# A change to a kernel

A Trainium2 kernel in raw Bass. Each change is traced through the code before it is run; then its result is given, and at the end why.

## The inputs

From the reference program:

~~~python
D_MODEL = 1024
BATCH = 1
SEQ = 256
DEPTH = 2
N_EVEN = (DEPTH + 1) // 2
N_ODD = DEPTH // 2
DN_ALPHA = (2.0 * DEPTH) ** 0.25
DN_BETA = (8.0 * DEPTH) ** -0.25
LN_EPS = 1e-5
NEG = -1e30
Q_BLOCK = 128
GM_WIDTH = D_MODEL // 2
GM_GROUPS = 4
GM_GROUP_DIM = GM_WIDTH // GM_GROUPS
GM_CHUNK = 128
MLA_HEADS = 8
MLA_NOPE = 64
MLA_ROPE = 32
MLA_V = 64
MLA_Q_RANK = D_MODEL // 4
MLA_KV_RANK = D_MODEL // 8
ROPE_BASE = 10000.0
AB_IN = 2 * GM_WIDTH + MLA_Q_RANK + MLA_KV_RANK + MLA_ROPE
AB_MIX = GM_WIDTH + MLA_HEADS * MLA_V
AB_SPLITS = (GM_WIDTH, 2 * GM_WIDTH, 2 * GM_WIDTH + MLA_Q_RANK,
             2 * GM_WIDTH + MLA_Q_RANK + MLA_KV_RANK)
NSA_HEADS = 16
NSA_GROUPS = 2
NSA_HPG = NSA_HEADS // NSA_GROUPS
NSA_DH = 64
NSA_CMP_LEN = 32
NSA_CMP_STRIDE = 16
NSA_CMP_HIDDEN = 256
NSA_SEL_LEN = 64
NSA_TOPK = 8
NSA_SEL_QBLOCK = 64
NSA_WINDOW = 512
NSA_BRANCHES = 3
NSA_KV = NSA_GROUPS * NSA_DH
C_MIX = NSA_HEADS * NSA_DH
NSA_FORCE = 1e4
MOE_GROUPS = 4
def setup_inputs(seed=0):
    out = dict(first_inputs(seed))
    for name, value in second_inputs(seed + 1).items():
        if name != "x":
            out[name + "_2"] = value
    return out
def setup_inputs(seed=0):
    import zlib
    import numpy as np
    out = dict(_drawn_inputs(seed))
    spreads = {}
    factors = {'ab_gm_ln_g': 2.713,
     'ab_gm_ln_b': 5.992,
     'ab_mla_q_norm': 4.85,
     'ab_mla_kv_norm': 3.336,
     'c_cmp_pos': 3.599,
     'c_gate_b': 4.971,
     'moe_b_rg': 4.641,
     'moe_b_re': 6.495,
     'q_gain_2': 8.0,
     'k_gain_2': 8.0,
     'conv_b_2': 3.816,
     'ln_g_2': 4.524,
     'ln_b_2': 5.206,
     'beta_attn_2': 5.353,
     'beta_conv_2': 5.39,
     'final_g_2': 2.839}
    for name, (base, spread) in spreads.items():
        noise = np.random.default_rng([zlib.crc32(name.encode()), seed]).standard_normal(out[name].shape)
        drawn = base * np.exp(spread * noise) if base else spread * noise
        out[name] = __import__('jax').numpy.asarray(drawn.astype(out[name].dtype))
    for name, factor in factors.items():
        out[name] = (out[name] * factor).astype(out[name].dtype)
    return out
~~~

## The kernel

This version passes the check below. Parts that the changes do not touch are left out, as marked.

~~~python
import math
from contextlib import ExitStack
import numpy as np
import concourse.bass as bass
from concourse import mybir
F32 = mybir.dt.float32
F32R = mybir.dt.float32r
BF16 = mybir.dt.bfloat16
U32 = mybir.dt.uint32
I32 = mybir.dt.int32
ALU = mybir.AluOpType
ACT = mybir.ActivationFunctionType
AX_X = mybir.AxisListType.X
P = 128
SEQ = 256
NT = SEQ // P
D = 1024
KD = D // P
CHUNK = 256
BANK = 512
UNIT = 1024
LOWEST = -3.0e38
NEG = -1e30
LN_EPS = 1e-5
RMS_EPS = 1e-6
DEPTH = 2
ALPHA = (2.0 * DEPTH) ** 0.25
GM_W, GM_G = 512, 4
Q_RANK, KV_RANK, ROPE = 256, 128, 32
MLA_H, NOPE, MLA_V = 8, 64, 64
MLA_D = NOPE + ROPE
NSA_H, NSA_G, DH = 16, 2, 64
CMP_LEN, CMP_STRIDE, CMP_HID = 32, 16, 256
N_CMP = SEQ // CMP_STRIDE - CMP_LEN // CMP_STRIDE + 1
MOE_G, MOE_E, MOE_HID = 4, 8, 256
N_EXP = MOE_G * MOE_E
Q_HEADS, KV_HEADS = 8, 2
QW, KVW, CONV_W, CONV_K = 512, 128, 512, 31
PEER_H, PEER_K, PEER_TOP = 8, 128, 16
STOP = None
class Program:
    def __init__(self, nc, ctx):
        self.nc, self.ctx = nc, ctx
        self.engine = {"tensor": nc.tensor, "vector": nc.vector, "scalar": nc.scalar,
                       "gpsimd": nc.gpsimd, "sync": nc.sync}
        self.done = {e: ctx.enter_context(nc.semaphore(f"{e}_done")) for e in self.engine}
        self.count = {e: 0 for e in self.engine}
        self.passed = {e: {} for e in self.engine}
    def wait(self, engine, tokens):
        for sem, value in tokens:
            if value > self.passed[engine].get(sem.name, 0):
                self.passed[engine][sem.name] = value
                self.engine[engine].wait_ge(sem, value)
    def op(self, engine, issue, *after):
        if engine != "tensor" and self.count[engine]:
            after += ((self.done[engine], self.count[engine]),)
        self.wait(engine, after)
        self.count[engine] += 1
        issue(self.engine[engine]).then_inc(self.done[engine], 1)
        return (self.done[engine], self.count[engine])
    def quiet(self, engine, issue, *after):
        self.wait(engine, after)
        issue(self.engine[engine])
    def dma(self, queue, dst, src, sem):
        self.engine[queue].dma_start(dst, src).then_inc(sem, 16)
    def latest(self, engine):
        return (self.done[engine], self.count[engine])
    def stage(self):
        tokens = [t for t in map(self.latest, ("tensor", "vector", "scalar", "gpsimd")) if t[1]]
        for e in ("tensor", "vector", "scalar", "gpsimd"):
            self.wait(e, tokens)
class Ring:
    def __init__(self, prog, name, queue, slots, width):
        self.prog, self.queue, self.n = prog, queue, slots
        self.buf = [prog.ctx.enter_context(prog.nc.sbuf_tensor(f"{name}{i}", [P, width], F32))
                    for i in range(slots)]
        self.sem = [prog.ctx.enter_context(prog.nc.semaphore(f"{name}_filled{i}"))
                    for i in range(slots)]
        self.fills = [0] * slots
        self.free = [()] * slots
        self.at = 0
    def load(self, *moves):
        s = self.at % self.n
        self.at += 1
        assert self.free[s] is not None, "the slot is in use"
        self.prog.wait(self.queue, self.free[s])
        self.free[s] = None
        for source, place in moves:
            self.fills[s] += 16
            self.prog.dma(self.queue, place(self.buf[s]), source, self.sem[s])
        return s, self.buf[s], (self.sem[s], self.fills[s])
    def release(self, s, *tokens):
        self.free[s] = tokens
def build(nc, A, out):
    with ExitStack() as ctx:
        _build(nc, ctx, A, out)
def _build(nc, ctx, A, out):
    p = Program(nc, ctx)
    def sb(name, shape, dt=F32):
        return ctx.enter_context(nc.sbuf_tensor(name, shape, dt))
    def PE(f, *after):
        return p.op("tensor", f, *after)
    def V(f, *after):
        return p.op("vector", f, *after)
    def S(f, *after):
        return p.op("scalar", f, *after)
    def G(f, *after):
        return p.op("gpsimd", f, *after)
    psum = [ctx.enter_context(nc.psum_tensor(f"bank{i}", [P, BANK], F32)) for i in range(8)]
    bank_free = [() for _ in range(8)]
    weights = Ring(p, "weight", "sync", 5, UNIT)
    vectors = Ring(p, "vector_param", "gpsimd", 2, D)
    def pair(name, shape):
        return sb(name + "_hi", shape, F32R)[:], sb(name + "_lo", shape, F32R)[:]
    SPLITS = 5
    splits = [pair(f"split{i}", [P, UNIT]) for i in range(SPLITS)]
    split_free = [() for _ in range(SPLITS)]
# ... lines 118 to 123 left out
    ones = sb("ones", [P, P])
    iota = sb("iota", [P, P])
    causal = sb("causal", [P, NT, SEQ])
    ARENA = 21376
    arena = sb("arena", [P, ARENA])
    top = [0]
    def fresh():
        p.stage()
        top[0] = 0
    def room(shape, parts=P, dt=F32):
        n = int(np.prod(shape))
        a = arena[0:parts, top[0]:top[0] + n]
        top[0] += n
        assert top[0] <= ARENA, top[0]
        if dt is BF16:
            a = a[:, 0:n // 2]
            top[0] -= n // 2
        if dt is not F32:
            a = a.bitcast(dt)
        if len(shape) == 2:
            a = a.rearrange("p (a b) -> p a b", a=shape[0])
        elif len(shape) == 3:
            a = a.rearrange("p (a b c) -> p a b c", a=shape[0], b=shape[1])
        elif len(shape) == 4:
            a = a.rearrange("p (a b c d) -> p a b c d", a=shape[0], b=shape[1], c=shape[2])
        return a
    def constant(name, tile):
        s = ctx.enter_context(nc.semaphore(f"{name}_loaded"))
        p.dma("scalar", tile, A[name], s)
        return (s, 16)
    t_ident = constant("c_ident", ident[:])
    t_iota = constant("c_iota", iota[:])
    t_causal = constant("c_causal", causal[:])
    t_ones = V(lambda e: e.memset(ones[:], 1.0))
    t_x = constant("x", x_rows[:])
    t_ctx = constant("ctx_2", ctx_rows[:])
    def bcast(ap, shape):
        return ap.broadcast_to(shape)
    def product(bank_ap, pairs, *after):
        for i, (lhsT, rhs, *tok) in enumerate(pairs):
            last = i == len(pairs) - 1
            f = lambda e, l=lhsT, r=rhs, a=(i == 0), z=last: e.matmul(bank_ap, l, r, start=a, stop=z)
            if last:
                return PE(f, *after, *tok)
            p.quiet("tensor", f, *after, *tok)
    def product3(bank_ap, pairs, *after):
        return product(bank_ap, [x for (l, r, *tok) in pairs for x in
                                 ((l[0], r[0], *tok), (l[0], r[1]), (l[1], r[0]))], *after)
    def at(parts, *index):
        return parts[0][index], parts[1][index]
    def split(parts, src, *after, engine=V):
        tok = S(lambda e: e.activation(parts[0], src, ACT.Copy), *after)
        return engine(lambda e: e.tensor_tensor(parts[1], src, parts[0].bitcast(F32), ALU.subtract), tok)
    announced, landed, ready = [], [], []
    def announce(*units):
        announced.extend(units)
    def shaped(buf, shape):
        n = int(np.prod(shape))
        return buf[:, 0:n] if len(shape) == 1 else buf[:, 0:n].rearrange("p (a b) -> p a b", a=shape[0])
    def feed():
        moved = True
        while moved:
            moved = False
# ... lines 187 to 191 left out
            if landed and split_free[i] is not None:
# ... lines 193 to 199 left out
                moved = True
    def take(shape, fed=True):
        if fed:
            feed()
        unit = ready.pop(0)
        assert list(unit[0][0].shape[1:]) == list(shape), (unit[0][0].shape, shape)
        return unit
    evac_turn = [0]
    def copy_out(dst, src, *after):
        evac_turn[0] += 1
        if evac_turn[0] % 2:
            return S(lambda e: e.activation(dst, src, ACT.Copy), *after)
        return V(lambda e: e.tensor_copy(dst, src), *after)
    def to_cols(dst, rows, n, banks, *after, evac=None):
        tokens = []
# ... lines 215 to 232 left out
    HK = KD // 2
    def announce_chunks(w, *chunks):
        for c0, cn in chunks:
            announce(*[(w[i * HK * P:(i + 1) * HK * P, c0:c0 + cn].rearrange("(k p) n -> p k n", p=P), (HK, cn))
                       for i in range(2)])
    def take_chunk(cn):
        units = [take((HK, cn)) for _ in range(2)]
        return (lambda k, cols: at(units[k // HK][0], slice(None), k % HK, cols),
                [u[1] for u in units], [u[2] for u in units])
    def release_splits(numbers, *tokens):
        for i in numbers:
            split_free[i] = tokens
    def project_rows(cols, cn, bank, *after):
        wt, numbers, tok = take_chunk(cn)
        for t in range(NT):
            o = psum[bank][:, t * CHUNK:t * CHUNK + cn]
            done = product3(o, [(at(cols, slice(None), k, slice(t * P, (t + 1) * P)), wt(k, slice(0, cn)))
                                for k in range(KD)], *after, *tok, *bank_free[bank])
        release_splits(numbers, done)
        return psum[bank][:].rearrange("p (t n) -> p t n", t=NT)[:, :, 0:cn], done
    def project_cols(cols, bank, *after):
        wt, numbers, tok = take_chunk(CHUNK)
        for j in range(2):
            o = psum[bank][:, j * SEQ:(j + 1) * SEQ]
            done = product3(o, [(wt(k, slice(j * P, (j + 1) * P)), at(cols, slice(None), k)) for k in range(KD)],
                            *after, *tok, *bank_free[bank])
        release_splits(numbers, done)
        return psum[bank][:].rearrange("p (j t) -> p j t", j=2), done
    def vector_row(*sources):
        at, moves = 0, []
        for v in sources:
            n = v.shape[0]
            moves.append((v.partition_broadcast(P), lambda b, a=at, n=n: b[:, a:a + n]))
            at += n
        return vectors.load(*moves)
    small = sb("small", [P, 128])
    small_at = [0]
    def tiny(n):
        if small_at[0] + n > 128:
            small_at[0] = 0
        a = small[:, small_at[0]:small_at[0] + n]
        small_at[0] += n
        return a
    def inv_root(dst, src, eps, *after):
        tok = V(lambda e: e.tensor_scalar(dst, src, eps, None, ALU.add), *after)
        tok = S(lambda e: e.activation(dst, dst, ACT.Sqrt), tok)
        return V(lambda e: e.reciprocal(dst, dst), tok)
    def normalise(dst, src, width, *after):
        n = -(-width // 512)
        w = width // n
        stats, mv, rstd = tiny(6 * n), tiny(2), tiny(1)
        for i in range(n):
            tok = V(lambda e, i=i: e.bn_stats(stats[:, 6 * i:6 * i + 6], src[:, w * i:w * (i + 1)]),
                    *after)
        tok = V(lambda e: e.bn_aggr(mv, stats), tok)
        tok = inv_root(rstd, mv[:, 1:2], LN_EPS, tok)
        return V(lambda e: e.tensor_scalar(dst, src, mv[:, 0:1], rstd, ALU.subtract, ALU.mult), tok)
    def rms_factor(src, width, scratch, eps, *after):
        ms, r = tiny(1), tiny(1)
        tok = V(lambda e: e.tensor_tensor_reduce(scratch, src, src, 1.0 / width, 0.0, ALU.mult,
                                                 ALU.add, ms), *after)
        return r, inv_root(r, ms, eps, tok)
    def affine_rows(rows, g, b, scratch_tok):
        sg, bg, tg = vector_row(g)
        sb_, bb, tb = vector_row(b)
        toks = []
        for t in range(NT):
            a = V(lambda e, t=t: e.tensor_tensor(rows[:, t, :], rows[:, t, :], bg[:, 0:g.shape[0]], ALU.mult),
                  scratch_tok[t], tg)
            toks.append(V(lambda e, t=t: e.tensor_tensor(rows[:, t, :], rows[:, t, :], bb[:, 0:g.shape[0]],
                                                         ALU.add), a, tb))
        vectors.release(sg, toks[-1])
        vectors.release(sb_, toks[-1])
        return toks
    def post_norm(g, b, residual_toks):
        toks = [normalise(x_rows[:, t, :], x_rows[:, t, :], D, residual_toks[t]) for t in range(NT)]
        return affine_rows(x_rows, g, b, toks)
    def add_scaled_residual(c0, cn, ps, done):
        return [V(lambda e, t=t: e.scalar_tensor_tensor(
            out=x_rows[:, t, c0:c0 + cn], in0=x_rows[:, t, c0:c0 + cn], scalar=ALPHA,
            in1=ps[:, t, :], op0=ALU.mult, op1=ALU.add), done) for t in range(NT)]
    def attention(tile, heads, nk, q_of, k_of, v_of, scale, mask, finish, bufs, *after):
        masked, prob, prob_t, neg_max, sums = bufs
        hg = BANK // nk
# ... lines 317 to 352 left out
        def flips(g):
            b = 2 + g % 2
            for i in range(4):
                tok = PE(lambda e, i=i: e.transpose(psum[b][:, i * P:(i + 1) * P],
                                                    prob[g % 3][:, i * P:(i + 1) * P], ident[:]),
                         *exp_tok[g], *bank_free[b])
            prob_free[g] = (tok,)
            tok = copy_out(prob_t[g % 3], psum[b][:], tok, *pt_free.get(g - 3, ()))
            bank_free[b] = (tok,)
            t_tok[g] = tok
        def values(g):
            for i in range(hg):
                h = order[g * hg + i]
                b = 4 + (h // 8) % 2
                o = psum[b][:, (h % 8) * DH:(h % 8 + 1) * DH]
                tok = product(o, [(prob_t[g % 3][:, (i * kt + j) * P:(i * kt + j + 1) * P], v_of(h, j))
                                  for j in range(kt)], t_tok[g], *bank_free[b])
                if (g * hg + i) % 8 == 7:
                    h -= h % 8
                    bank_free[b] = finish(h, psum[b][:].rearrange("p (h d) -> p h d", h=8),
                                          sums[:, h:h + 8], tok)
            pt_free[g] = (tok,)
# ... lines 375 to 381 left out
    def attention_buffers():
        return ([room([BANK]) for _ in range(2)], [room([BANK]) for _ in range(3)],
                [room([BANK]) for _ in range(3)], room([NSA_H]), room([NSA_H]))
    def mixer_0():
# ... lines 386 to 391 left out
        toks = {}
# ... lines 393 to 395 left out
        for j, (_, cn, dst, first) in enumerate(parts_of_h):
# ... lines 397 to 409 left out
        s_pos = ctx.enter_context(nc.semaphore("positions_loaded"))
        p.wait("scalar", [p.latest("vector")])
        p.dma("scalar", pos_i, A["positions"], s_pos)
        p.dma("scalar", freq, A["c_freq"], s_pos)
        tok = V(lambda e: e.tensor_copy(pos, pos_i), (s_pos, 32))
        tok = V(lambda e: e.tensor_tensor(ang, bcast(pos.unsqueeze(2), [P, NT, half]),
                                          bcast(freq.unsqueeze(1), [P, NT, half]), ALU.mult), tok)
        tok = V(lambda e: e.tensor_scalar(turns, ang, 1.0 / (2 * math.pi), None, ALU.mult), tok)
        magic = 1.5 * 2.0 ** 23
        tok = V(lambda e: e.tensor_scalar(turns, turns, magic, None, ALU.add), tok)
        tok = V(lambda e: e.tensor_scalar(turns, turns, magic, None, ALU.subtract), tok)
# ... lines 421 to 450 left out
        QD = MLA_H * MLA_D
# ... lines 452 to 477 left out
        tok = None
# ... lines 479 to 492 left out
        for j, (dst, src) in enumerate(((qc, q_rows), (kc, k_rows))):
# ... lines 494 to 529 left out
            def finish(h0, ps, sums, tok, t=t):
                tok = V(lambda e: e.reciprocal(inv, sums), tok)
                tok = V(lambda e: e.tensor_tensor(
                    mix[:, t, GM_W:].rearrange("p (h d) -> p h d", h=8), ps,
                    bcast(inv.unsqueeze(2), [P, 8, DH]), ALU.mult), tok)
                t_mix.append(tok)
                return (tok,)
# ... lines 537 to 541 left out
        toks = output_projection(mix, A["ab_w_o"][0], add_scaled_residual, x_cols, *t_mix)
        return post_norm(A["ln1_g"][0], A["ln1_b"][0], toks)
    def rotate(x1, x2, o1, o2, c, s, a1, a2, *after):
        t1 = V(lambda e: e.tensor_tensor(a1, x1, s, ALU.mult), *after)
        t2 = V(lambda e: e.tensor_tensor(a2, x2, s, ALU.mult), *after)
        t3 = V(lambda e: e.tensor_tensor(o1, x1, c, ALU.mult), t1, t2)
        t3 = V(lambda e: e.tensor_tensor(o1, o1, a2, ALU.subtract), t3)
        t4 = V(lambda e: e.tensor_tensor(o2, x2, c, ALU.mult), t3)
        return V(lambda e: e.tensor_tensor(o2, o2, a1, ALU.add), t4)
    def output_projection(mix_rows, w, add, cols, *after, evac=None):
        t_cols = to_cols(cols, lambda k, t: mix_rows[:, t, k * P:(k + 1) * P], KD, (0, 1, 2, 3), *after,
                         evac=evac)
        toks = None
        announce_chunks(w, *[(c0, CHUNK) for c0 in range(0, D, CHUNK)])
        for j, c0 in enumerate(range(0, D, CHUNK)):
            b = 4 + j % 2
            ps, done = project_rows(cols, CHUNK, b, *t_cols)
            toks = add(c0, CHUNK, ps, done)
            bank_free[b] = tuple(toks)
        return toks
    def moe(layer, t_in):
        fresh()
        t_cols = to_cols(x_cols, lambda k, t: x_rows[:, t, k * P:(k + 1) * P], KD, (0, 1, 2, 3), *t_in)
        NL = MOE_G + N_EXP
# ... lines 566 to 570 left out
        for now, before in zip(ups + [[]], [[]] + downs):
# ... lines 572 to 580 left out
        tok = V(lambda e: e.tensor_tensor(lg, psum[6][:, 0:NT * NL].rearrange("p (t n) -> p t n", t=NT),
                                          bcast(rb[:, 0:NL].unsqueeze(1), [P, NT, NL]), ALU.add), done, t_rb)
        bank_free[6] = (tok,)
# ... lines 584 to 586 left out
        tok = V(lambda e: e.memset(g8, LOWEST), tok)
        tok = V(lambda e: e.tensor_copy(g8[:, :, 0:MOE_G], lg[:, :, 0:MOE_G]), tok)
# ... lines 589 to 592 left out
        tok = V(lambda e: e.tensor_copy(gsel, gi[:, :, 0]), tok)
        tok = V(lambda e: e.tensor_tensor(ohg, bcast(iota[:, 0:MOE_G].unsqueeze(1), [P, NT, MOE_G]),
                                          bcast(gsel.unsqueeze(2), [P, NT, MOE_G]), ALU.is_equal), tok, t_iota)
        ge, gsum = room([NT, MOE_G]), room([NT])
        tok = V(lambda e: e.tensor_tensor(ge, lg[:, :, 0:MOE_G], bcast(gm8[:, :, 0:1], [P, NT, MOE_G]),
                                          ALU.subtract), tok)
# ... lines 599 to 604 left out
        tok = V(lambda e: e.tensor_reduce(esel, picked, AX_X, ALU.add), tok)
# ... lines 606 to 609 left out
        tok = V(lambda e: e.tensor_tensor(p2, em8[:, :, 1], em8[:, :, 0], ALU.subtract), tok)
        t_p2 = S(lambda e: e.activation(p2, p2, ACT.Exp), tok)
        tok = V(lambda e: e.tensor_copy(eif, ei[:, :, 0:2]), tok)
        tok = V(lambda e: e.tensor_reduce(gsum, ge, AX_X, ALU.add), tok, t_ge)
        tok = V(lambda e: e.scalar_tensor_tensor(out=p1, in0=p2, scalar=1.0, in1=gsum, op0=ALU.add,
                                                 op1=ALU.mult), tok, t_p2)
        tok = V(lambda e: e.reciprocal(p1, p1), tok)
        tok = V(lambda e: e.tensor_tensor(p2, p2, p1, ALU.mult), tok)
# ... lines 618 to 624 left out
        tok = V(lambda e: e.tensor_tensor(oh1, oh1, oh2, ALU.add), tok)
# ... lines 626 to 679 left out
    def store(rows, *after):
        s = ctx.enter_context(nc.semaphore("stored"))
        p.wait("sync", after)
        p.dma("sync", out.rearrange("b (t p) d -> p (b t) d", p=P), rows, s)
        p.wait("sync", [(s, 16)])
    def mixer_1(t_in):
# ... lines 686 to 695 left out
        s_sw = ctx.enter_context(nc.semaphore("swap_loaded"))
        p.wait("scalar", [p.latest("vector"), p.latest("tensor")])
        p.dma("scalar", swap, A["c_swap"], s_sw)
        t_swap = (s_sw, 16)
        NG = 3 * NSA_H
# ... lines 701 to 741 left out
        tok = V(lambda e: e.tensor_tensor(gates, ps, bcast(gb[:, 0:NG].unsqueeze(1), [P, NT, NG]), ALU.add),
                done, t_gb)
        bank_free[4] = (tok,)
        vectors.release(sv, tok)
        t_gate = S(lambda e: e.activation(gates, gates, ACT.Sigmoid), tok)
        NB = NSA_G * N_CMP
# ... lines 748 to 752 left out
        s_pc = ctx.enter_context(nc.semaphore("cmp_pos_loaded"))
        p.wait("scalar", [p.latest("vector")])
        p.dma("scalar", pos_col, A["cmp_pos_t"], s_pc)
        hid_rows = room([CMP_HID])
        PER = 4
# ... lines 758 to 799 left out
        def q_of(h, ts):
            half = (h % 2) * DH
            return q[half:half + DH, h // 2, ts]
        cmask = room([NT, 3, N_CMP])
        s_cm = ctx.enter_context(nc.semaphore("cmp_mask_loaded"))
# ... lines 805 to 858 left out
                def finish(h0, ps, sums, tok, t=t, br=br):
                    tok = V(lambda e: e.reciprocal(factor, sums), tok)
                    g0 = (br + 1) * NSA_H + h0
                    tok = V(lambda e: e.tensor_tensor(factor, factor, gates[:, t, g0:g0 + 8], ALU.mult), tok)
                    tok = V(lambda e: e.tensor_tensor(part, ps, bcast(factor.unsqueeze(2), [P, 8, DH]),
                                                      ALU.mult), tok)
                    o = o_rows[:, t, h0 * DH:(h0 + 8) * DH].rearrange("p (h d) -> p h d", h=8)
                    t_o.append(V(lambda e: e.tensor_tensor(o, o, part, ALU.add), tok))
                    return (tok,)
# ... lines 868 to 872 left out
        toks = output_projection(o_rows, A["c_w_o"][0], add_scaled_residual, x_cols, *t_o)
        return post_norm(A["ln1_g"][1], A["ln1_b"][1], toks)
    NMOD = 6 * KD
# ... lines 876 to 879 left out
    def modulation():
        c2, bm = room([KD, 2]), room([DEPTH, NMOD])
        s_c = ctx.enter_context(nc.semaphore("conditions_loaded"))
        p.wait("scalar", [p.latest("vector"), p.latest("tensor")])
        for dst, n in ((c2, "cond"), (bm, "b_mod_t"), (rope_cos[:], "c_rope_cos"), (rope_sin[:], "c_rope_sin")):
            p.dma("scalar", dst, A[n], s_c)
# ... lines 886 to 915 left out
    def spread_gate(l, stream, first, *after):
        diag = room([KD, P])
        tok = V(lambda e: e.tensor_tensor(diag, bcast(ident[:].unsqueeze(1), [P, KD, P]),
                                          bcast(mod[l][:, first:first + KD, stream].unsqueeze(2), [P, KD, P]),
                                          ALU.mult), *after, t_ident)
        for h in range(2):
            done = product(psum[6 + h][:, :], [(ones[:], diag[:, 4 * h:4 * h + 4, :])], tok, t_ones,
                           *bank_free[6 + h])
            tok2 = V(lambda e: e.tensor_copy(gate_row[:, h * 512:(h + 1) * 512], psum[6 + h][:, :]), done)
            bank_free[6 + h] = (tok2,)
        return tok2
    def modulated_cols(dst, rows, l, shift, stream, after):
        normed = room([NT, D])
        toks = []
# ... lines 930 to 934 left out
        def evac(k0, ps, tok):
            m = moved[k0 // 2 % 2]
            for k in (k0, k0 + 1):
                sc, sh = mod[l][:, shift + KD + k, stream:stream + 1], mod[l][:, shift + k, stream:stream + 1]
                tok = V(lambda e: e.tensor_scalar(m[:, k - k0, :], ps[:, k - k0, :], sc, sh, ALU.mult, ALU.add),
                        tok)
            return split(at(dst, slice(None), slice(k0, k0 + 2)), m, tok)
# ... lines 942 to 944 left out
    def qkv(cols, l, with_q, rotary, key_at, after):
        NHEAD = Q_HEADS + KV_HEADS
# ... lines 947 to 949 left out
        toks = []
        chunks = (0, 256, 512) if with_q else (512,)
        announce_chunks(w_in, *[(c0, CHUNK) for c0 in chunks])
        for j, c0 in enumerate(chunks):
            b = 4 + j % 2
            ps, done = project_rows(cols, CHUNK, b, *after)
            if c0 < QW:
                tok = (copy_out(flat[:, :, c0:c0 + CHUNK], ps, done),)
            else:
                tok = (copy_out(flat[:, :, QW:QW + KVW], ps[:, :, 0:KVW], done),)
                tok += (copy_out(val_rows[:, key_at // P:key_at // P + NT, :], ps[:, :, KVW:], *tok),)
            bank_free[b] = tok
            toks += tok
        h0 = 0 if with_q else Q_HEADS
        nh = NHEAD - h0
        sg, gains, t_g = vectors.load(
# ... lines 966 to 972 left out
        for t in range(NT):
# ... lines 974 to 991 left out
            tok = V(lambda e, t=t: e.tensor_copy(kdup, bcast(qk[:, t, Q_HEADS:, :].unsqueeze(2),
                                                             [P, KV_HEADS, 2, DH])), tok, p.latest("tensor"))
            for g in range(KV_HEADS):
                done = PE(lambda e, g=g: e.transpose(psum[6][:, g * P:(g + 1) * P],
# ... lines 996 to 1001 left out
            if with_q:
# ... lines 1003 to 1009 left out
                out_toks.append(kt)
        vectors.release(sg, p.latest("vector"))
        return q_cols, out_toks + toks
    def conformer(cols, l, dst, after):
        NC = CONV_W // P
        PAD = CONV_K // 2
        w_in = A["w_in_2"][l]
        g = room([NC, SEQ + 2 * PAD])
        y = room([NC, SEQ])
        a, gt = room([NC, SEQ]), room([2, SEQ])
        cw = room([NC, CONV_K + 1])
        s_cw = ctx.enter_context(nc.semaphore(f"conv_w_loaded_{len(param_sems)}"))
        param_sems[len(param_sems)] = s_cw
        p.wait("scalar", [p.latest("vector"), p.latest("tensor")])
        p.dma("scalar", cw, A["conv_wb_t"][l], s_cw)
        tok = V(lambda e: e.memset(g, 0.0))
        U0 = QW + 2 * KVW
        t_a = []
        announce_chunks(w_in, *[(U0 + i * CONV_W + j * CHUNK, CHUNK) for j in range(2) for i in range(2)])
        for j in range(2):
            ps, done = project_cols(cols, 4, *after)
            t_a.append(copy_out(a[:, 2 * j:2 * j + 2, :], ps, done))
            bank_free[4] = (t_a[-1],)
            ps, done = project_cols(cols, 5, *after)
            tok = S(lambda e, ps=ps: e.activation(gt, ps, ACT.Sigmoid), done, p.latest("vector"))
            bank_free[5] = (tok,)
            tok = V(lambda e, j=j: e.tensor_tensor(g[:, 2 * j:2 * j + 2, PAD:PAD + SEQ], a[:, 2 * j:2 * j + 2, :],
                                                   gt, ALU.mult), tok, t_a[-1])
        for i in range(CONV_K):
            for c in range(NC):
                w, src = cw[:, c, i:i + 1], g[:, c, i:i + SEQ]
                if i == 0:
                    tok = V(lambda e, c=c, w=w, src=src: e.tensor_scalar(
                        y[:, c, :], src, w, cw[:, c, CONV_K:], ALU.mult, ALU.add), tok, (s_cw, 16))
                else:
                    tok = V(lambda e, c=c, w=w, src=src: e.scalar_tensor_tensor(
                        out=y[:, c, :], in0=src, scalar=w, in1=y[:, c, :], op0=ALU.mult, op1=ALU.add), tok)
        t_rows = []
        for t in range(NT):
            for c in range(NC):
                done = PE(lambda e, c=c, t=t: e.transpose(psum[6 + t][:, c * P:(c + 1) * P],
                                                          y[:, c, t * P:(t + 1) * P], ident[:]),
                          tok, *bank_free[6 + t])
            t_rows.append(copy_out(dst[:, t, :], psum[6 + t][:, :], done))
            bank_free[6 + t] = (t_rows[-1],)
        t_rows = [normalise(dst[:, t, :], dst[:, t, :], CONV_W, t_rows[t]) for t in range(NT)]
        t_rows = affine_rows(dst, A["ln_g_2"][l], A["ln_b_2"][l], t_rows)
        return S(lambda e: e.activation(dst, dst, ACT.Silu), *t_rows)
    def merge(l, o_attn, o_conv, rows, after):
        beta = room([KD])
        s_b = ctx.enter_context(nc.semaphore(f"beta_loaded_{len(param_sems)}"))
        param_sems[len(param_sems)] = s_b
        p.wait("scalar", [p.latest("vector"), p.latest("tensor")])
        p.dma("scalar", beta, A["beta_t"][l], s_b)
        scratch = room([QW])
        toks = []
        for src in (o_attn, o_conv):
# ... lines 1067 to 1071 left out
        def evac(k0, ps, tok):
            m = moved[k0 // 2 % 2]
            tok = V(lambda e: e.tensor_tensor(m, ps, bcast(beta[:, k0:k0 + 2].unsqueeze(2), [P, 2, SEQ]),
                                              ALU.mult), tok, (s_b, 16))
            return split(at(x_cols, slice(None), slice(k0, k0 + 2)), m, tok)
        t_cols = to_cols(x_cols, lambda k, t: (o_attn[:, t, k * P:(k + 1) * P] if k < QW // P else
                                               o_conv[:, t, (k * P - QW):(k * P - QW) + P]),
                         KD, (0, 1, 2, 3), *toks, evac=evac)
# ... lines 1080 to 1090 left out
    def attend(l, rows, stream, nk, after):
# ... lines 1092 to 1095 left out
        p.stage()
        key_at = 0 if stream else SEQ
        q_cols, t_qkv = qkv(x_cols, l, True, not stream, key_at, t_cols)
        o_attn, o_conv = room([NT, QW]), room([NT, CONV_W])
        inv = room([8])
# ... lines 1101 to 1103 left out
            def finish(h0, ps, sums, tok, t=t):
                tok = V(lambda e: e.reciprocal(inv, sums), tok)
                t_o.append(V(lambda e: e.tensor_tensor(o_attn[:, t, :].rearrange("p (h d) -> p h d", h=8), ps,
                                                       bcast(inv.unsqueeze(2), [P, 8, DH]), ALU.mult), tok))
                return (t_o[-1],)
# ... lines 1109 to 1115 left out
    def peer(l, rows, stream, t_in):
        fresh()
        spread_gate(l, stream, 5 * KD, t_in)
        t_cols = modulated_cols(x_cols, rows, l, 3 * KD, stream, [t_in])
        top[0] = 0
        p.stage()
        HT = PEER_H * PEER_TOP
        slots = room([3, SEQ])
        w_parts = room([3, SEQ], dt=BF16)
        NQ = 4
        KQ = PEER_K // NQ
        TB = SEQ // KQ
        dense = [room([SEQ, KQ])]
        hot2 = [room([TB, PEER_K], dt=BF16) for _ in range(2)]
        apart = [room([TB, PEER_K], dt=BF16) for _ in range(2)]
        hot1 = room([TB, KQ], dt=BF16)
        hot1w = [room([TB, 3, KQ], dt=BF16) for _ in range(2)]
        act = [room([SEQ]) for _ in range(2)]
        scaled = room([SEQ])
        kept = top[0]
        q = room([PEER_H, SEQ])
        keys = room([PEER_H, PEER_K])
        s_k = ctx.enter_context(nc.semaphore(f"peer_keys_loaded_{l}{stream}"))
        p.wait("scalar", [p.latest("vector"), p.latest("tensor")])
        p.dma("scalar", keys, A["peer_keys_t"][l], s_k)
        t_q = []
        announce_chunks(A["peer_wq_2"][l], *[(j * CHUNK, CHUNK) for j in range(4)])
        for j in range(4):
# ... lines 1144 to 1147 left out
        NS = 2 * PEER_H
        score = room([NS, PEER_K])
        best2 = room([NS, PEER_TOP])
        key_u = room([NS, PEER_TOP], dt=U32)
        key_f = room([NS, PEER_TOP])
        flat_score = score.rearrange("p i k -> p (i k)")
        cand = flat_score.rearrange("p (h a b) -> p h a b", h=PEER_H, a=PEER_TOP)
        pick = flat_score.rearrange("p (s k) -> p s k", k=PEER_TOP)
        best, place_u = room([PEER_H, PEER_TOP]), room([PEER_H, PEER_TOP], dt=U32)
        row_u, col_u = room([HT], dt=U32), room([HT], dt=U32)
        row_f, col_f = room([HT]), room([HT])
        chosen = room([2, HT])
        wsum = room([PEER_H])
        t_slots, t_parts = [], []
        dense_tok, read_dense = {}, {}
        hot_free, hot2_tok, hot1_tok, built = {}, {}, {}, {}
        distance, apart_free, apart_at = {}, [(), ()], [0]
        S2 = [P, TB, PEER_K]
        def key_slots(n, c):
            t0 = n % KQ * TB
            return slots[:, c, t0:t0 + TB].unsqueeze(2)
        def second_distance(n, squared=True):
            i = apart_at[0] % 2
            apart_at[0] += 1
            d = apart[i]
            tok = G(lambda e: e.tensor_tensor(d, bcast(iota[:].unsqueeze(1), S2), bcast(key_slots(n, 1), S2),
                                              ALU.subtract), t_slots[n % KQ * TB // P], *apart_free[i])
            if squared:
                tok = G(lambda e: e.tensor_tensor(d, d, d, ALU.mult), tok)
            distance[n] = (i, squared, tok)
        def second_hots(n):
            i, squared, tok = distance[n]
            if not squared:
                tok = S(lambda e: e.activation(apart[i], apart[i], ACT.Square), tok)
            hot2_tok[n] = S(lambda e: e.activation(hot2[n % 2], apart[i], ACT.Relu, bias=1.0, scale=-1.0),
                            tok, *hot_free.get(n - 2, ()))
            apart_free[i] = (hot2_tok[n],)
        def second_hots_at_once(n):
            hot2_tok[n] = V(lambda e: e.tensor_tensor(hot2[n % 2], bcast(iota[:].unsqueeze(1), S2),
                                                      bcast(key_slots(n, 1), S2), ALU.is_equal),
                            t_slots[n % KQ * TB // P], *hot_free.get(n - 2, ()))
        def first_hots(n):
            qt, t0 = n // KQ, n % KQ * TB
            s1, s3 = [P, TB, KQ], [P, TB, 3, KQ]
            tok = V(lambda e: e.tensor_tensor(hot1, bcast(iota[:, qt * KQ:(qt + 1) * KQ].unsqueeze(1), s1),
                                              bcast(key_slots(n, 0), s1), ALU.is_equal), t_slots[n % KQ * TB // P])
            parts = w_parts[:, :, t0:t0 + TB].rearrange("p c t -> p t c")
            hot1_tok[n] = V(lambda e: e.tensor_tensor(hot1w[n % 2], bcast(hot1.unsqueeze(2), s3),
                                                      bcast(parts.unsqueeze(3), s3), ALU.mult),
                            tok, t_parts[n % KQ * TB // P], *hot_free.get(n - 2, ()))
        def build_batch(n):
            qt, j = divmod(n, KQ)
            i, t0, b = n % 2, j * TB, 2 + n % 2
            for m in range(TB):
                for c in range(3):
                    f = lambda e: e.matmul(psum[b][:, m * KQ:(m + 1) * KQ], hot2[i][:, m, :], hot1w[i][:, m, c, :],
                                           start=(c == 0), stop=(c == 2))
                    if m == TB - 1 and c == 2:
                        done = PE(f)
                    else:
                        p.quiet("tensor", f, hot2_tok[n], hot1_tok[n], *bank_free[b])
            hot_free[n] = (done,)
            built[n] = done
        def keep_batch(n):
            qt, j = divmod(n, KQ)
            t0, b = j * TB, 2 + n % 2
            tok = S(lambda e: e.activation(dense[qt % 2][:, t0:t0 + TB, :],
                                           psum[b][:, 0:TB * KQ].rearrange("p (t k) -> p t k", t=TB), ACT.Copy),
                    built[n], *read_dense.get(qt - 2, ()))
            bank_free[b] = (tok,)
            dense_tok[qt] = tok
        def weight_parts(ts, after):
            rest = act[0][:, ts]
            tok = V(lambda e: e.tensor_copy(w_parts[:, 0, ts], slots[:, 2, ts]), after)
            tok = V(lambda e: e.tensor_tensor(rest, slots[:, 2, ts], w_parts[:, 0, ts], ALU.subtract), tok)
            tok = V(lambda e: e.tensor_copy(w_parts[:, 1, ts], rest), tok)
            tok = V(lambda e: e.tensor_tensor(rest, rest, w_parts[:, 1, ts], ALU.subtract), tok)
            return V(lambda e: e.tensor_copy(w_parts[:, 2, ts], rest), tok)
        EARLY, EVERY = P // TB, 7
        ticks, early = [0], [0]
        def early_batch():
            n = early[0]
            early[0] += 1
            if n == 0:
                second_distance(0)
            if n + 1 < EARLY:
                second_distance(n + 1)
            second_hots(n)
            first_hots(n)
            if n >= 1:
                keep_batch(n - 1)
            build_batch(n)
            if n == EARLY - 1:
                keep_batch(n)
        def tick():
            ticks[0] += 1
            if t_slots and ticks[0] % EVERY == 0 and early[0] < EARLY:
                early_batch()
        def top16(values, best, index, after):
            steps = (lambda e, i: e.max(best(i)[:, 0:8], values[i]),
                     lambda e, i: e.max_index(index(i)[:, 0:8], best(i)[:, 0:8], values[i]),
                     lambda e, i: e.match_replace(values[i], best(i)[:, 0:8], values[i], LOWEST),
                     lambda e, i: e.max(best(i)[:, 8:16], values[i]),
                     lambda e, i: e.max_index(index(i)[:, 8:16], best(i)[:, 8:16], values[i]))
            for f in steps:
                for i in range(len(values)):
                    after = V(lambda e: f(e, i), after)
                    tick()
            return after
        for t in range(NT):
            ts = slice(t * P, (t + 1) * P)
            for b in range(4):
                c, h0 = b % 2, b // 2 * 4
                half = c * DH
                for h in range(h0, h0 + 4):
                    done = PE(lambda e: e.matmul(
                        psum[b][:, (h - h0) * P:(h - h0 + 1) * P], q[half:half + DH, h, ts],
                        keys[half:half + DH, h, :], start=True, stop=True), *t_q, (s_k, 16), *bank_free[b])
                tok = copy_out(score[:, 2 * h0 + c:2 * h0 + c + 7:2, :],
                               psum[b][:, :].rearrange("p (i k) -> p i k", k=PEER_K), done, p.latest("vector"))
                bank_free[b] = (tok,)
            tok = top16([score[:, i, :] for i in range(NS)], lambda i: best2[:, i, :], lambda i: key_u[:, i, :],
                        p.latest("scalar"))
            tok = V(lambda e: e.tensor_copy(key_f, key_u), tok)
            halves = best2.rearrange("p (h c) k -> p h c k", c=2)
# ... lines 1273 to 1279 left out
            tok = V(lambda e: e.tensor_tensor(w3, w3, bcast(wsum.unsqueeze(2), [P, PEER_H, PEER_TOP]),
                                              ALU.subtract), tok)
            tok = S(lambda e: e.activation(w3, w3, ACT.Exp), tok)
            tok = V(lambda e: e.tensor_reduce(wsum, w3, AX_X, ALU.add), tok)
# ... lines 1284 to 1291 left out
            for c, place in enumerate((row_f, col_f)):
                tok = V(lambda e: e.tensor_tensor(
                    pick, bcast(iota[:, 0:PEER_TOP].unsqueeze(1), [P, HT, PEER_TOP]),
                    bcast(place.unsqueeze(2), [P, HT, PEER_TOP]), ALU.is_equal), tok)
                pick4 = pick.rearrange("p (h s) k -> p h s k", h=PEER_H)
                keys4 = key_f.rearrange("p (h c) k -> p h c k", c=2)[:, :, c, :].unsqueeze(2)
# ... lines 1298 to 1303 left out
            bank_free[6] = (tok,)
            t_slots.append(tok)
            t_parts.append(weight_parts(ts, tok))
            tick()
        while early[0] < EARLY:
            early_batch()
        top[0] = kept
        dense.append(room([SEQ, KQ]))
        ahead = [n for n in range(EARLY, KQ) if n % 3 != 2]
        second_distance(ahead.pop(0), False)
        second_distance(ahead.pop(0), False)
        for n in range(EARLY, KQ):
            first_hots(n)
            if n in distance:
                second_hots(n)
                if ahead:
                    second_distance(ahead.pop(0), False)
            else:
                second_hots_at_once(n)
            if n > EARLY:
                keep_batch(n - 1)
            build_batch(n)
        keep_batch(KQ - 1)
        hidden_tok, act_tok, scaled_tok, round_tok, parts_tok, parts_free = {}, {}, {}, {}, {}, {}
        us = [(A["peer_u_t"][l, i].rearrange("p (k e) -> p k e", k=KD), (KD, P)) for i in range(PEER_K)]
        vs = [(A["peer_v_2"][l, i * P:(i + 1) * P, :], (D,)) for i in range(PEER_K)]
        LAG = 3
        for i in range(PEER_K + LAG):
            announce(*us[i:i + 1], *(vs[i - LAG:i - LAG + 1] if i >= LAG else ()))
        def scaled_parts(i1):
            return at(hidden_parts[i1 % 2], slice(None), i1 // 2 % 2)
        def hidden(i1):
            ut, number, tw = take((KD, P), False)
            b = i1 % 2
            done = product3(psum[b][:, 0:SEQ], [(at(ut, slice(None), k), at(x_cols, slice(None), k))
                                                for k in range(KD)], tw, *t_cols, *bank_free[b])
            release_splits([number], done)
            hidden_tok[i1] = done
        def activate(i1):
            b = i1 % 2
            tok = S(lambda e: e.activation(act[b], psum[b][:, 0:SEQ], ACT.Gelu), hidden_tok[i1],
                    *scaled_tok.get(i1 - 2, ()))
            bank_free[b] = (tok,)
            act_tok[i1] = tok
        def weigh(i1):
            qt, kk = divmod(i1, KQ)
            tok = V(lambda e: e.tensor_tensor(scaled, act[i1 % 2], dense[qt % 2][:, :, kk], ALU.mult),
                    act_tok[i1], dense_tok[qt], *parts_tok.get(i1 - 1, ()))
            read_dense[qt] = (tok,)
            scaled_tok[i1] = (tok,)
        def round_part(i1):
            round_tok[i1] = S(lambda e: e.activation(scaled_parts(i1)[0], scaled, ACT.Copy), *scaled_tok[i1],
                              *parts_free.get(i1 - 4, ()))
        def rest_part(i1):
            hi, lo = scaled_parts(i1)
            tok = V(lambda e: e.tensor_tensor(lo, scaled, hi.bitcast(F32), ALU.subtract), round_tok[i1])
            parts_tok[i1] = (tok,)
# ... lines 1361 to 1440 left out
        toks = []
# ... lines 1442 to 1460 left out
def host_layout(inputs):
    a = {n: np.asarray(v) for n, v in inputs.items()}
    def tiles(v):
        return v.reshape(NT, P, -1).transpose(1, 0, 2)
# ... lines 1465 to 1478 left out
    d["c_iota"] = np.tile(np.arange(P, dtype=np.float32), (P, 1))
# ... lines 1480 to 1484 left out
    d["c_freq"] = np.tile(f.astype(np.float32), (P, 1))
# ... lines 1486 to 1498 left out
    row, col = (np.repeat(np.arange(SEQ // 64), 64), np.tile(np.arange(64), SEQ // 64))
# ... lines 1500 to 1511 left out
def kernel(**inputs):
    import concourse.bacc as bacc
    from concourse.bass_utils import run_bass_kernel_spmd
    nc = bacc.Bacc("TRN2", target_bir_lowering=False, num_devices=1)
    arrays, aps = {}, {}
    for name, a in host_layout(inputs).items():
        arrays[f"in_{name}"] = a
        aps[name] = nc.dram_tensor(f"in_{name}", a.shape, mybir.dt.from_np(a.dtype), kind="ExternalInput").ap()
    out = nc.dram_tensor("out_0_dram", (1, SEQ, D), F32, kind="ExternalOutput").ap()
    build(nc, aps, out)
    r = run_bass_kernel_spmd(nc, [arrays], core_ids=[0])
    return r.results[0]["out_0_dram"]
~~~

## The check

Each version is built for the chip and then run in the instruction-level simulator with its race detector on. The run must end, and the outputs must be finite and agree with the reference within bounds. A version can fail by a data race, a semaphore race, a deadlock, NaN or inf, wrong values, a read of memory that it has not written, or a refusal by the build. The simulator fills memory that was never written with NaN and refuses most reads of bytes that still belong to an earlier tile. The race detector takes semaphore waits and drains, with what follows from them, as order. Queue order serves between TensorE's matmuls and transposes, except in the row-tile case below; on another engine it does not order a compute instruction's write after an earlier compute instruction's read, whatever the distance. It also counts as data races, when nothing orders them, two engines on one PSUM bank and 32-partition quadrant, reads included; two matmuls from different row tiles of one tiling mode into one bank and quadrant; and two Pool instructions in which different Q7 cores both read or both write the same 16 partitions, the cores being counted from each operand's start partition. A wait on an engine's compute instruction covers its earlier compute instructions. Most reads of SBUF or PSUM bytes last written under another tensor's name are refused, padding included.

## Change 1, to the kernel above

~~~diff
--- before.py
+++ after.py
@@ -51,8 +51,8 @@
             if value > self.passed[engine].get(sem.name, 0):
                 self.passed[engine][sem.name] = value
                 self.engine[engine].wait_ge(sem, value)
-    def op(self, engine, issue, *after):
-        if engine != "tensor" and self.count[engine]:
+    def op(self, engine, issue, *after, beside=False):
+        if engine != "tensor" and self.count[engine] and not beside:
             after += ((self.done[engine], self.count[engine]),)
         self.wait(engine, after)
         self.count[engine] += 1
@@ -102,6 +102,8 @@
         return p.op("tensor", f, *after)
     def V(f, *after):
         return p.op("vector", f, *after)
+    def V_beside(f, *after):
+        return p.op("vector", f, *after, beside=True)
     def S(f, *after):
         return p.op("scalar", f, *after)
     def G(f, *after):
@@ -1035,21 +1037,22 @@
             bank_free[5] = (tok,)
             tok = V(lambda e, j=j: e.tensor_tensor(g[:, 2 * j:2 * j + 2, PAD:PAD + SEQ], a[:, 2 * j:2 * j + 2, :],
                                                    gt, ALU.mult), tok, t_a[-1])
+        toks = [tok] * NC
         for i in range(CONV_K):
             for c in range(NC):
                 w, src = cw[:, c, i:i + 1], g[:, c, i:i + SEQ]
                 if i == 0:
-                    tok = V(lambda e, c=c, w=w, src=src: e.tensor_scalar(
-                        y[:, c, :], src, w, cw[:, c, CONV_K:], ALU.mult, ALU.add), tok, (s_cw, 16))
+                    toks[c] = V_beside(lambda e, c=c, w=w, src=src: e.tensor_scalar(
+                        y[:, c, :], src, w, cw[:, c, CONV_K:], ALU.mult, ALU.add), toks[c], (s_cw, 16))
                 else:
-                    tok = V(lambda e, c=c, w=w, src=src: e.scalar_tensor_tensor(
-                        out=y[:, c, :], in0=src, scalar=w, in1=y[:, c, :], op0=ALU.mult, op1=ALU.add), tok)
+                    toks[c] = V_beside(lambda e, c=c, w=w, src=src: e.scalar_tensor_tensor(
+                        out=y[:, c, :], in0=src, scalar=w, in1=y[:, c, :], op0=ALU.mult, op1=ALU.add), toks[c])
         t_rows = []
         for t in range(NT):
             for c in range(NC):
                 done = PE(lambda e, c=c, t=t: e.transpose(psum[6 + t][:, c * P:(c + 1) * P],
                                                           y[:, c, t * P:(t + 1) * P], ident[:]),
-                          tok, *bank_free[6 + t])
+                          toks[c], *bank_free[6 + t])
             t_rows.append(copy_out(dst[:, t, :], psum[6 + t][:, :], done))
             bank_free[6 + t] = (t_rows[-1],)
         t_rows = [normalise(dst[:, t, :], dst[:, t, :], CONV_W, t_rows[t]) for t in range(NT)]
@@ -1128,7 +1131,7 @@
         dense = [room([SEQ, KQ])]
         hot2 = [room([TB, PEER_K], dt=BF16) for _ in range(2)]
         apart = [room([TB, PEER_K], dt=BF16) for _ in range(2)]
-        hot1 = room([TB, KQ], dt=BF16)
+        hot1 = [room([TB, KQ], dt=BF16) for _ in range(2)]
         hot1w = [room([TB, 3, KQ], dt=BF16) for _ in range(2)]
         act = [room([SEQ]) for _ in range(2)]
         scaled = room([SEQ])
@@ -1161,6 +1164,7 @@
         t_slots, t_parts = [], []
         dense_tok, read_dense = {}, {}
         hot_free, hot2_tok, hot1_tok, built = {}, {}, {}, {}
+        distance1 = {}
         distance, apart_free, apart_at = {}, [(), ()], [0]
         S2 = [P, TB, PEER_K]
         def key_slots(n, c):
@@ -1189,12 +1193,25 @@
         def first_hots(n):
             qt, t0 = n // KQ, n % KQ * TB
             s1, s3 = [P, TB, KQ], [P, TB, 3, KQ]
-            tok = V(lambda e: e.tensor_tensor(hot1, bcast(iota[:, qt * KQ:(qt + 1) * KQ].unsqueeze(1), s1),
+            tok = V(lambda e: e.tensor_tensor(hot1[0], bcast(iota[:, qt * KQ:(qt + 1) * KQ].unsqueeze(1), s1),
                                               bcast(key_slots(n, 0), s1), ALU.is_equal), t_slots[n % KQ * TB // P])
             parts = w_parts[:, :, t0:t0 + TB].rearrange("p c t -> p t c")
-            hot1_tok[n] = V(lambda e: e.tensor_tensor(hot1w[n % 2], bcast(hot1.unsqueeze(2), s3),
+            hot1_tok[n] = V(lambda e: e.tensor_tensor(hot1w[n % 2], bcast(hot1[0].unsqueeze(2), s3),
                                                       bcast(parts.unsqueeze(3), s3), ALU.mult),
                             tok, t_parts[n % KQ * TB // P], *hot_free.get(n - 2, ()))
+        def first_distance(n):
+            h, s1 = hot1[n % 2], [P, TB, KQ]
+            tok = G(lambda e: e.tensor_tensor(h, bcast(iota[:, n // KQ * KQ:(n // KQ + 1) * KQ].unsqueeze(1), s1),
+                                              bcast(key_slots(n, 0), s1), ALU.subtract),
+                    t_slots[n % KQ * TB // P])
+            tok = S(lambda e: e.activation(h, h, ACT.Square), tok)
+            distance1[n] = S(lambda e: e.activation(h, h, ACT.Relu, bias=1.0, scale=-1.0), tok)
+        def product_hots(n):
+            t0, s3 = n % KQ * TB, [P, TB, 3, KQ]
+            parts = w_parts[:, :, t0:t0 + TB].rearrange("p c t -> p t c")
+            hot1_tok[n] = G(lambda e: e.tensor_tensor(hot1w[n % 2], bcast(hot1[n % 2].unsqueeze(2), s3),
+                                                      bcast(parts.unsqueeze(3), s3), ALU.mult),
+                            distance1[n], t_parts[n % KQ * TB // P], *hot_free.get(n - 2, ()))
         def build_batch(n):
             qt, j = divmod(n, KQ)
             i, t0, b = n % 2, j * TB, 2 + n % 2
@@ -1228,12 +1245,15 @@
         def early_batch():
             n = early[0]
             early[0] += 1
-            if n == 0:
-                second_distance(0)
-            if n + 1 < EARLY:
-                second_distance(n + 1)
+            for m in range(n + (n > 0), min(n + 2, EARLY)):
+                if m % 4 != 3:
+                    first_distance(m)
+                second_distance(m, False)
             second_hots(n)
-            first_hots(n)
+            if n % 4 != 3:
+                product_hots(n)
+            else:
+                first_hots(n)
             if n >= 1:
                 keep_batch(n - 1)
             build_batch(n)
@@ -1249,11 +1269,12 @@
                      lambda e, i: e.match_replace(values[i], best(i)[:, 0:8], values[i], LOWEST),
                      lambda e, i: e.max(best(i)[:, 8:16], values[i]),
                      lambda e, i: e.max_index(index(i)[:, 8:16], best(i)[:, 8:16], values[i]))
+            toks = [(after, p.latest("vector"))] * len(values)
             for f in steps:
                 for i in range(len(values)):
-                    after = V(lambda e: f(e, i), after)
+                    toks[i] = (V_beside(lambda e: f(e, i), *toks[i]),)
                     tick()
-            return after
+            return toks[-1][0]
         for t in range(NT):
             ts = slice(t * P, (t + 1) * P)
             for b in range(4):
~~~

### Trace

1. Hunks in order.
 - `op` gains `beside=False`, which skips the wait on the engine's own latest count.
 - `V_beside` wraps it for Vector.
 - `conformer`: the single `tok` chain becomes `toks[c]`, four chains over `y[:, c, :]`, `g`, `cw`; the transposes into banks 6 and 7 wait on `toks[c]`.
 - `hot1` becomes two BF16 arena tiles `[8, 32]`.
 - `distance1 = {}` is added.
 - `first_hots` uses `hot1[0]`; new `first_distance` (Pool, then two ScalarE) and `product_hots` (Pool) use `hot1[n % 2]`.
 - `early_batch`: issue-ahead loop, unsquared distances, and `n % 4 != 3` choosing between the two routes.
 - `top16`: one chain per `values[i]` through `V_beside`.

2. `op` and `V_beside`. The count still rises by one per instruction, and `wait` still drops only values already passed. Does a wait on a Vector count remain meaningful with several in flight? The check counts a wait on an engine's compute instruction as covering its earlier compute instructions, so value k has one meaning. Any ordinary `V` afterwards waits for the full count. No fault.

3. `conformer`. At i=0, all four `toks[c]` hold the token of the last `g` multiply, which waited for every earlier Vector instruction, the memset included; `(s_cw, 16)` is also waited for by c=0. At i=1, c=0, the instruction reads and writes `y[:, 0, :]` and waits on the token from i=0, c=0, four instructions back. At i=30 the same holds with `src = g[:, c, 30:286]`, inside the 286-wide row. Do two chains share a written byte? Each writes only its own c; `g` and `cw` are only read. The Trainium skill's page on VectorE warns that DRAIN does not make a same-engine read-after-write safe; here each such read has its semaphore wait. Every transpose reads one c and waits on `toks[c]`, the i=30 token. `normalise` comes through `V`, so it waits for all. Closed by `toks[c] = V_beside(..., toks[c])`.

4. Space for the second `hot1`. KQ = 128/4 = 32 and TB = 256/32 = 8. In fp32 words:
 - slots 768, w_parts 384, dense 8192, hot2 1024, apart 1024, hot1 2 × 128 = 256, hot1w 768, act 512, scaled 256.
 - `kept` = 13184.
 - With q 2048 and keys 1024: 16256. Then score 2048, best2, key_u and key_f 768, best and place_u 256, row/col tiles 512, chosen 256, wsum 8 gives 20104, under 21376 on the printed lines.
 - After `top[0] = kept`, the second dense tile gives 13184 + 8192 = 21376.
 `assert top[0] <= ARENA` admits equality. That is 85504 bytes of 85504, with no printed `room` later. Lines 1144-1147 and 1361-1440 are left out, so an unseen `room` there cannot be ruled out; nothing printed refuses.

5. `top16`. `toks = [(after, p.latest("vector"))] * len(values)` gives every chain the entry wait that `V` used to add. In chain i: `max` writes best 0:8, `max_index` reads it, `match_replace` overwrites `values[i]` after waiting on `max_index`, then `max` and `max_index` again. Is the in-place replacement ordered after both earlier readers of `values[i]`? It waits on `max_index`, which waited on `max`. Different i touch different slices in the printed call. The return value is the last-issued chain instruction, which covers the earlier ones. A `tick()` between may insert Vector work that uses no `best`, `index` or `values` bytes. Good.

6. `first_distance` operands. Pool subtracts two SBUF operands into BF16, as `second_distance` does; no PSUM is touched. Differences are integers of magnitude at most 127, exact in BF16; squares may round, yet a nonzero square stays at least 1, so Relu(1 − d²) is exactly 0 or 1. Pool waits on its own latest count, so consecutive Pool instructions are ordered. `product_hots` waits on `distance1[n]`, `t_parts` and `hot_free` for `hot1w[n % 2]`. Legal and exact.

7. `early_batch` by hand, EARLY = 128/8 = 16.
 - n=0: m = 0, 1. `first_distance(0)` writes `hot1[0]`, `first_distance(1)` writes `hot1[1]`; `product_hots(0)` reads `hot1[0]`.
 - n=1: m = 2, writes `hot1[0]` on Pool after `product_hots(0)` on Pool, ordered by the own-engine wait; `product_hots(1)` reads `hot1[1]`.
 - n=2: m = 3, skipped by `m % 4 != 3`; `product_hots(2)` reads `hot1[0]`.
 - n=3: m = 4, and `first_distance(4)` writes `hot1[4 % 2] = hot1[0]` on Pool, then Square and Relu rewrite it on ScalarE. Next `first_hots(3)` writes `hot1[0]` on Vector.
 Both batches 3 and 4 therefore use `hot1[0]`, because `first_hots` ignores the parity of n.

8. Does anything order that Vector write against the Pool and ScalarE accesses? Its waits are `t_slots[n % KQ * TB // P]`, which is `t_slots[0]` finished before any early batch, and the Vector's own latest count. The Vector instructions since the first early batch are `top16` chain steps; their waits go to the chain and to `after`, fixed before this batch. None waits on `distance1[4]`, on the Pool write, or on `product_hots(2)`. The `hot_free` wait belongs to the second instruction of `first_hots`, and is on PE for batch 1. So Vector's write to `hot1[0]` is unordered with the Pool write and both ScalarE rewrites of batch 4, and with the Pool read of batch 2.

9. The reverse direction: `product_hots(4)` waits on `distance1[4]`, `t_parts[0]` and `hot_free[2]`, none of which follows `first_hots(3)`. The Trainium skill's architecture page says engines run independently and synchronise only through semaphores. If Vector lands last, batch 4 multiplies batch 3's one-hots, also wrong in value.

10. Remaining places. The same collision recurs at n=7 with m=8 and n=11 with m=12. At n=15 there is no m=16, but `first_hots(15)` still writes `hot1[0]` against the unwaited Pool read of `product_hots(14)`. `apart` is safe: `second_distance` waits on `apart_free`. `hot1w` is safe through `hot_free`.

11. Weighing. The chains in `conformer` and `top16` close, and the arena fits exactly. The shared `hot1[0]` is met in the fourth early batch with no wait between engines, on every schedule. The race detector should report it before any output comparison; wrong values would be the consequence. Forecast: a data race in SBUF.

Verdict before the run: it fails with a data race (chance of passing: 3 in 100).

### Result

The version failed with a data race.

~~~text
RaceCondition: Single-core race (core 0)
WRITE(arena) without proper synchronization with prior op READ(arena) which is Pool instruction #29, but this WRITE is only synchronized with Pool instructions through #4.
Prior Instruction I-20496 :  PL TensorTensor wait:S[gpsimd_done]>=4 out=[dt.bfloat16@arena_set+23296:[[42752, 128], [1, 768]]] in=[dt.bfloat16@arena_set+22784:[[42752, 128], [32, 8], [0, 3], [1, 32]], dt.bfloat16@arena_set+1536:[[42752, 128], [1, 8], [256, 3], [0, 32]]] op=AluOpType.mult  update:S[gpsimd_done]++1
Current Instruction I-20655 : DVE TensorTensor wait:S[vector_done]>=1736 out=[dt.bfloat16@arena_set+22784:[[42752, 128], [1, 256]]] in=[dt.float32@iota_set:[[128, 128], [0, 8], [1, 32]], dt.float32@arena_set+24:[[21376, 128], [1, 8], [0, 32]]] op=AluOpType.is_equal  update:S[vector_done]++1
~~~

## Trying a fix

Steps 7 to 10 found it. The DVE write at bfloat16 offset 22784 is `first_hots(3)` on `hot1[0]`; the Pool read, Pool instruction #29, is `product_hots(0)`. `first_hots` must keep parity, and each reuse of a `hot1` tile must wait for its last product, on either engine.

~~~diff
--- before.py
+++ after.py
@@ -1194,15 +1194,19 @@
             qt, t0 = n // KQ, n % KQ * TB
             s1, s3 = [P, TB, KQ], [P, TB, 3, KQ]
-            tok = V(lambda e: e.tensor_tensor(hot1[0], bcast(iota[:, qt * KQ:(qt + 1) * KQ].unsqueeze(1), s1),
-                                              bcast(key_slots(n, 0), s1), ALU.is_equal), t_slots[n % KQ * TB // P])
+            h = hot1[n % 2]
+            used = [hot1_tok[n - 2]] if n - 2 in hot1_tok else []
+            tok = V(lambda e: e.tensor_tensor(h, bcast(iota[:, qt * KQ:(qt + 1) * KQ].unsqueeze(1), s1),
+                                              bcast(key_slots(n, 0), s1), ALU.is_equal),
+                    t_slots[n % KQ * TB // P], *used)
             parts = w_parts[:, :, t0:t0 + TB].rearrange("p c t -> p t c")
-            hot1_tok[n] = V(lambda e: e.tensor_tensor(hot1w[n % 2], bcast(hot1[0].unsqueeze(2), s3),
+            hot1_tok[n] = V(lambda e: e.tensor_tensor(hot1w[n % 2], bcast(h.unsqueeze(2), s3),
                                                       bcast(parts.unsqueeze(3), s3), ALU.mult),
                             tok, t_parts[n % KQ * TB // P], *hot_free.get(n - 2, ()))
         def first_distance(n):
             h, s1 = hot1[n % 2], [P, TB, KQ]
+            used = [hot1_tok[n - 2]] if n - 2 in hot1_tok else []
             tok = G(lambda e: e.tensor_tensor(h, bcast(iota[:, n // KQ * KQ:(n // KQ + 1) * KQ].unsqueeze(1), s1),
                                               bcast(key_slots(n, 0), s1), ALU.subtract),
-                    t_slots[n % KQ * TB // P])
+                    t_slots[n % KQ * TB // P], *used)
             tok = S(lambda e: e.activation(h, h, ACT.Square), tok)
             distance1[n] = S(lambda e: e.activation(h, h, ACT.Relu, bias=1.0, scale=-1.0), tok)
~~~

Batch 3 now uses `hot1[1]` after `product_hots(1)`, and `first_distance(5)` waits for `first_hots(3)`; batches 7, 11, 15 and 16 follow the same rule. Every added wait names an instruction issued earlier, so no cycle arises, and the arena total stays 21376. The first race may have hidden another in the new chains or in left-out lines, but the printed waits close, so a pass is likely. Chance of passing: 90 in 100.

The patched version passed the check.

The pass confirms the parity tile and the two waits together; neither was run without the other, and the patched version was not run on a chip. It cures the fault. Vector's batch 3 and Pool's batch 5 give up running ahead of the other engine's last use of their tile. For even batches the wait in `first_distance` adds nothing, since Pool already waits on itself. No further place in the printed lines needs mending.

## Why change 1 failed

A tile written on one engine and read on another needs a semaphore wait between the last read and the next write when these two are on different engines. Adding a second `hot1` tile supplied none, and `first_hots` kept to one slot while the Pool route alternated. The wait on an engine's own latest count orders nothing on another engine beyond what that engine's earlier instructions had already waited for.

Before change 1, `hot1` was touched by Vector alone, each instruction waiting on the last. A chip could be harmed: the Trainium skill's architecture page says engines synchronise only through semaphores (not run).

The trace in hindsight. The forecast before the run was right. Steps 7 and 8 decided it, and both hold. Step 8 named the Pool read of batch 2 and the rewrites of batch 4; the run reported the earlier read by `product_hots(0)`, unordered for the same reason. The further collisions in step 10 come from the same tile choice, and the patched version has none of them. Its pass settles, for the simulator, the `V_beside` chains of steps 3 and 5 and the exact arena fit of step 4, where lines were left out.

To carry over. When a tile becomes a two-slot tile shared by a Vector route and a Pool and ScalarE route, check that both routes choose the slot by the same index, and that each first write is ordered, by a semaphore wait or by what follows from one, after the other route's last read of that slot.
